# A change to a kernel

A Trainium2 kernel in raw Bass. Each change is traced through the code before it is run; then its result is given, and at the end why.

## The inputs

From the reference program:

~~~python
D_MODEL = 1024
BATCH = 1
SEQ = 512
DEPTH = 1
PLE_DIM = 256
HEAD_DIM = 64
A_Q_HEADS = 8
A_KV_HEADS = 2
A_GROUP = A_Q_HEADS // A_KV_HEADS
A_WINDOW = 128
B_HEADS = 8
B_PATTERNS = ((128, 1), (512, 4), (2048, 16))
N_HEADS_TOTAL = A_Q_HEADS + B_HEADS
A_Q = A_Q_HEADS * HEAD_DIM
A_KV = A_KV_HEADS * HEAD_DIM
B_W = B_HEADS * HEAD_DIM
D_IN = A_Q + 2 * A_KV + 3 * B_W
D_MIX = A_Q + B_W
D_FF = 2816
NUM_BUCKETS = 32
MAX_DISTANCE = 2048
BLOCK = 128
EPS = 1e-6
NEG_INF = -1e30
DEPTH_2 = 2
CTX_LEN = 256
GRID_W = 64
FOURIER_WIDTH = D_MODEL // 4
N_FOURIER_HEADS = 4
FOURIER_HEAD_DIM = FOURIER_WIDTH // N_FOURIER_HEADS
V_HEAD_DIM = 64
QK_NOPE_DIM = 64
QK_ROPE_DIM = 32
QK_HEAD_DIM = QK_NOPE_DIM + QK_ROPE_DIM
N_MLA_HEADS = (D_MODEL - FOURIER_WIDTH) // V_HEAD_DIM
MLA_WIDTH = N_MLA_HEADS * V_HEAD_DIM
Q_LORA_RANK = 384
KV_LORA_RANK = 128
MIX_WIDTH = FOURIER_WIDTH + MLA_WIDTH
IN_PROJ_WIDTH = FOURIER_WIDTH + Q_LORA_RANK + KV_LORA_RANK + QK_ROPE_DIM
def setup_inputs(seed=0):
    out = dict(first_inputs(seed))
    for name, value in second_inputs(seed + 1).items():
        if name != "x":
            out[name + "_2"] = value
    return out
def setup_inputs(seed=0):
    import zlib
    import numpy as np
    out = dict(_drawn_inputs(seed))
    spreads = {}
    factors = {'sinks': 8.0,
     'ffn2_pre_g': 2.878,
     'ffn2_post_g': 4.119,
     'ple_pre_g': 5.462,
     'ctx_2': 7.904,
     'c_ctx_2': 2.847,
     'b_ada_2': 3.662,
     'g_mix_2': 8.0,
     'b_fourier_2': 8.0,
     'g_q_a_2': 8.0,
     'w_q_b_2': 3.04,
     'g_kv_a_2': 8.0,
     'g_ffn_2': 8.0,
     'b_dw_2': 8.0,
     'g_final_2': 2.829}
    for name, (base, spread) in spreads.items():
        noise = np.random.default_rng([zlib.crc32(name.encode()), seed]).standard_normal(out[name].shape)
        drawn = base * np.exp(spread * noise) if base else spread * noise
        out[name] = __import__('jax').numpy.asarray(drawn.astype(out[name].dtype))
    for name, factor in factors.items():
        out[name] = (out[name] * factor).astype(out[name].dtype)
    return out
~~~

## The kernel

This version passes the check below. Parts that the changes do not touch are left out, as marked.

~~~python
from contextlib import ExitStack
import math
import numpy as np
import concourse.bass as bass
from concourse import mybir
F32 = mybir.dt.float32
F32R = mybir.dt.float32r
ALU = mybir.AluOpType
ACT = mybir.ActivationFunctionType
AX_X = mybir.AxisListType.X
P = 128
D = 1024
KD = D // P
TL, TC = 512, 256
DFF = 2816
KF = DFF // P
SLAB = 8 * P
RAW = 2
HL = 4
# ... lines 20 to 25 left out
MLA_H, NOPE, ROPE = 12, 64, 32
MLA_SCALE = (NOPE + ROPE) ** -0.5
NMOD = 48
# ... lines 29 to 67 left out
TW = TL + TC
# ... lines 69 to 71 left out
        self.at, self.n = {}, 0
    def add(self, name, tiles):
        self.at[name] = self.n
# ... lines 75 to 85 left out
    def __init__(self, sem, primed=0):
        self.sem, self.n, self.primed = sem, primed, primed
    def span(self, units):
        s = Span(self.sem, self.n)
        self.n += units
        return s
class Span:
    def __init__(self, sem, base):
        self.sem, self.base = sem, base
    def on(self, k):
        v = self.base + k + 1
        return self.sem, max(v, 0) if isinstance(v, int) else v
# ... lines 98 to 107 left out
def build(nc, d):
    ctx = ExitStack()
    with ctx:
# ... lines 111 to 120 left out
        KB = 1024
# ... lines 122 to 124 left out
        mod = sb("mod", [P, 2, NMOD, 2])
# ... lines 126 to 141 left out
        XN = place["next"]
        xnh = sb("xnh", [P, KD, TL], F32R)
        xnl = sb("xnl", [P, KD, TL], F32R)
        HM = place["next"]
        hmh = sb("hmh", [P, KF, TL], F32R)
        hml = sb("hml", [P, KF, TL], F32R)
        SH = place["next"]
# ... lines 149 to 153 left out
        gate = sb("gate", [P, TL], at=HM + 100 * KB)
# ... lines 155 to 157 left out
        rstd = sb("rstd", [P, TL], at=SH)
        tmp = sb("tmp", [P, 2, TL], at=SH + 2 * KB)
        nt = dict(sq=sb("nt_sq", [P, 4, TL], at=HM + 60 * KB), rstd=rstd, tmp=tmp)
        nt_r2 = dict(nt, rstd=r2)
        fsb = sb("fsb", [P, 4, TL], at=XN)
        pn_ffn = dict(sq=sb("pf_sq", [P, 4, TL], at=XN + 8 * KB), rstd=rstd, tmp=tmp)
        pn_hm = dict(sq=sb("ph_sq", [P, 4, TL], at=HM + 48 * KB), rstd=rstd, tmp=tmp)
        f_hm = sb("f_hm", [P, KD, TL], at=HM + 72 * KB)
# ... lines 166 to 169 left out
        xch = sb("xch", [P, KD, TC], F32R, at=HM + 72 * KB)
        xcl = sb("xcl", [P, KD, TC], F32R, at=HM + 80 * KB)
# ... lines 172 to 193 left out
        nt_c = dict(sq=nt["sq"], rstd=sb("rstd_c", [P, TC], at=HM + 104 * KB), tmp=sb("tmp_c", [P, 2, TC], at=HM + 105 * KB))
# ... lines 195 to 216 left out
        yout = sb("yout", [P, KD, TL], at=XN)
# ... lines 218 to 253 left out
        def col(name, n=0):
            return cols[:, bass.ds(COLS.at[name] + n, 1)]
        hi_done, lo_done, used = r["slab_hi"].span(0), r["slab_lo"].span(0), r["slab_used"].span(0)
# ... lines 257 to 264 left out
        def split_hi(e, s0, i=0):
            if isinstance(i, int) and s0 + BODY * i >= count["slabs"]:
                return
            e.wait_ge(raw_full[s0 % RAW], 16 * (s0 // RAW + 1) + 16 * (BODY // RAW) * i)
            e.wait_ge(*used.on(s0 + BODY * i - HL))
            n = width(s0, i)
            e.activation(whi[:, s0 % HL, 0:n], raw[:, s0 % RAW, 0:n], ACT.Copy).then_inc(hi_done.sem, 1)
        def split_lo(e, s0, i=0):
            if isinstance(i, int) and s0 + BODY * i >= count["slabs"]:
                return
            e.wait_ge(*hi_done.on(s0 + BODY * i))
            n = width(s0, i)
            e.tensor_tensor(wlo[:, s0 % HL, 0:n], raw[:, s0 % RAW, 0:n], whi[:, s0 % HL, 0:n].bitcast(F32),
                            ALU.subtract).then_inc(lo_done.sem, 1)
        def slab(s0):
            return whi[:, s0 % HL, :], wlo[:, s0 % HL, :]
        def ring_act(e, base, n, evac=lambda j, i: None):
            def step(j, i):
                e.wait_ge(*used.on(base + BODY * i + j))
                evac(j, i)
                split_hi(e, base + j + HL, i)
            units(e, n, BODY, step)
        def ring_dve(e, base, n, evac=lambda j, i: None):
            def step(j, i):
                e.wait_ge(*used.on(base + BODY * i + j))
                evac(j, i)
                split_lo(e, base + j + HL, i)
            units(e, n, BODY, step)
        def ring_pe(e, base, n, mms):
            def step(j, i):
                e.wait_ge(*lo_done.on(base + BODY * i + j))
                mms(j, i, *slab(base + j)).then_inc(used.sem, 1)
            units(e, n, BODY, step)
# ... lines 298 to 303 left out
        def dense(e, out, w, acts, T, kb=KD, wait_k=None):
# ... lines 305 to 318 left out
        def keep_busy(e, n, bank):
            for _ in range(n):
                e.matmul(ps[:, bank, :], ones[:], ident[:].unsqueeze(1).broadcast_to([P, 4, P]), start=True, stop=True,
                         skip_group_check=True)
        def load_x(e, c):
            e.dma_start(x[:, 2 * c:2 * c + 2, :], d["xT"][:, 2 * c:2 * c + 2, :]).then_inc(x_full[c], 16)
        class Setup:
# ... lines 326 to 372 left out
            def act_store(self, e, part):
                m, a, b = ((0, 0, 3), (0, 3, 6), (0, 6, 8), (1, 0, 3), (1, 3, 6), (1, 6, 8))[part]
                src = tab[:, 2 * m:2 * m + 2, :].rearrange("p c x -> p (c x)").unsqueeze(1)
# ... lines 376 to 402 left out
        class Norm:
            def __init__(self, srcs, ready, T, dim, t, gain=None, shift=None, outs=None, plain=None, bank=4, order=None,
                         acc=False, fam=""):
# ... lines 406 to 422 left out
            def act_squares(self, e, first=0, last=None):
                for n in range(first, self.n if last is None else last):
                    self.ready(e, n)
                    if n >= 4:
                        e.wait_ge(*(self.adds if self.acc else self.ss).on(n - 4))
                    e.activation(self.square(n), self.srcs[n], ACT.Square).then_inc(self.sq.sem, 1)
# ... lines 429 to 431 left out
            def dve_adds(self, e, first, last):
                for n in range(first, last):
                    e.wait_ge(*self.sq.on(n))
                    if n >= 2:
                        e.wait_ge(*self.adds.on(n - 2))
                    e.tensor_tensor(self.square(0), self.square(0), self.square(n), ALU.add).then_inc(self.adds.sem, 1)
            def pe_sums(self, e):
                for n in (0, self.n - 1):
                    if n == 0:
                        e.wait_ge(*self.adds.on(self.n - 3))
                    else:
                        e.wait_ge(*self.sq.on(n))
                    for b in range(self.T // P):
                        mm = e.matmul(ps[:, self.bank, b:b + 1], self.square(n)[:, b * P:(b + 1) * P], ones[:, 0:1],
                                      start=n == 0 and b == 0, stop=n > 0, skip_group_check=True)
                    mm.then_inc(self.ss.sem, 1)
            def pe_spread(self, e):
                for b in range(self.T // P):
                    e.wait_ge(*self.diag.on(b))
                    mm = e.matmul(ps[:, self.bank, b * P:(b + 1) * P], ones[:], self.t["rstd"][:, b * P:(b + 1) * P],
                                  start=b == 0, stop=True, skip_group_check=True)
                mm.then_inc(self.rs.sem, 1)
            def pe_stats(self, e, first=0, last=None):
                for n in range(first, self.n if last is None else last):
                    e.wait_ge(*self.sq.on(n))
                    e.matmul(ps[:, self.bank, 0:self.T], ones[:], self.t["sq"][:, n % 4, 0:self.T], start=n == 0,
                             stop=n == self.n - 1, skip_group_check=True).then_inc(self.ss.sem, 1)
            def act_std(self, e, half=False):
                f = 4.0 if half else 1.0
                if self.acc:
                    e.wait_ge(*self.ss.on(1))
                    e.activation(self.roots, ps[:, self.bank, 0:self.T // P], ACT.Sqrt,
                                 scale=f / self.dim, bias=eps[:, int(half):int(half) + 1]).then_inc(self.std.sem, 1)
                    return
                e.wait_ge(*self.ss.on(self.n - 1))
                e.activation(self.t["rstd"][:, 0:self.T], ps[:, self.bank, 0:self.T], ACT.Sqrt,
                             scale=f / self.dim, bias=eps[:, int(half):int(half) + 1]).then_inc(self.std.sem, 1)
            def dve_rstd(self, e):
                e.wait_ge(*self.std.on(0))
                if self.acc:
                    e.reciprocal(self.roots, self.roots).then_inc(self.inv.sem, 1)
                    e.wait_ge(*self.inv.on(0))
                    for b in range(self.T // P):
                        e.tensor_scalar(self.t["rstd"][:, b * P:(b + 1) * P], ident[:], self.roots[:, b:b + 1], None,
                                        ALU.mult).then_inc(self.diag.sem, 1)
                    return
                e.reciprocal(self.t["rstd"][:, 0:self.T], self.t["rstd"][:, 0:self.T]).then_inc(self.rs.sem, 1)
# ... lines 479 to 492 left out
            def act_hi(self, e, first=0, last=None):
                for n in range(first, self.n if last is None else last):
                    e.wait_ge(*self.tmp.on(n))
                    e.activation(self.outs[0][:, n, 0:self.T], self.t["tmp"][:, n % 2, 0:self.T], ACT.Identity,
                                 bias=self.shift(n)).then_inc(self.hi.sem, 1)
            def dve_tiles(self, e, first=0, last=None):
                last = self.n if last is None else last
                e.wait_ge(*self.rs.on(0))
                def lo(n):
                    e.wait_ge(*self.hi.on(n))
                    e.scalar_tensor_tensor(out=self.outs[1][:, n, 0:self.T], in0=self.t["tmp"][:, n % 2, 0:self.T],
                                           scalar=self.shift(n), in1=self.outs[0][:, n, 0:self.T].bitcast(F32),
                                           op0=ALU.add, op1=ALU.subtract).then_inc(self.out.sem, 1)
                for n in range(first, last):
                    if n >= 2:
                        e.wait_ge(*self.out.on(n - 2))
                    e.scalar_tensor_tensor(out=self.t["tmp"][:, n % 2, 0:self.T], in0=self.srcs[n],
                                           scalar=self.gain(n), in1=self.inverse,
                                           op0=ALU.mult, op1=ALU.mult).then_inc(self.tmp.sem, 1)
                    if n > first:
                        lo(n - 1)
                lo(last - 1)
            def dve_plain(self, e):
# ... lines 516 to 522 stand in the diff
                self.l, self.first = l, take("ada", NMOD)
                self.prod, self.prod_d = r["prod"].span(NMOD), r["prod_d"].span(NMOD)
                self.acc = r["mod_acc"].span(2 * NMOD)
                self.mod, self.gain = r["mod"].span(1), r["gain"].span(4)
            def pool(self, e):
                e.wait_ge(*setup.silu.on(0))
                def tile(j, i):
                    a = 2 * i + j
                    e.wait_ge(ada_full[j], 16 * (self.first // 2 + 1) + 16 * i)
                    e.wait_ge(*self.acc.on(2 * a - 2))
                    e.tensor_tensor(prod[:], ada[:, j, :], silu_c[:, 0, :], ALU.mult).then_inc(self.prod.sem, 1)
                units(e, NMOD, 2, tile)
            def dve(self, e, a, slot):
                e.wait_ge(*self.prod.on(a))
                e.tensor_tensor(ada[:, slot, :], ada[:, slot, :], silu_c[:, 1, :], ALU.mult).then_inc(self.prod_d.sem, 1)
            def act(self, e, a, slot):
                for v, (done, p_) in enumerate(((self.prod, prod[:]), (self.prod_d, ada[:, slot, :]))):
                    e.wait_ge(*done.on(a))
                    e.activation(p_, p_, ACT.Copy, accum_out=mod[:, self.l, bass.ds(a, 1), v]).then_inc(self.acc.sem, 1)
            def finish(self, e):
                e.wait_ge(*self.acc.on(2 * NMOD - 1))
# ... lines 544 to 556 left out
            def on(self, n):
                sp, k = self.units[n]
                return sp.on(k)
        class PreNorm:
            def __init__(self, stream, ready, gain, shift, post=None, hosted=False, late=False, t=None, bank=4,
                         acc=False, outs=None, fam=""):
                xs, T = stream
                self.late = late
                self.norm = Norm([xs[:, n, 0:T] for n in range(KD)], ready, T, D, t or (nt_r2 if late else nt), gain, shift,
                                 outs or (xnh, xnl), bank=bank, order=post.order if late and post else None, acc=acc,
                                 fam=fam)
# ... lines 568 to 593 left out
            def dve(self, e):
                if self is first_pre:
                    setup.dve_rest(e)
                if self.stats:
                    self.norm.dve_rstd(e)
                if not self.late:
# ... lines 600 to 608 stand in the diff
                self.out = Tiles([(on_dve, order.index(n)) for n in range(KD)])
# ... lines 610 to 623 stand in the diff
            def updates(self, e, first=0, last=KD):
                m = self.norm
                e.wait_ge(*m.rs.on(0))
# ... lines 627 to 634 stand in the diff
                        self.next.dve_scaled(e, at - 2)
                self.add(e, self.order[last - 1])
                if self.next is not None:
                    self.next.dve_scaled(e, KD - 2)
                    self.next.dve_scaled(e, KD - 1)
        class GateUp:
# ... lines 641 to 650 left out
            def pe(self, e):
                T, acts = self.T, (xnh, xnl)
                def mms(j, i, hi, lo):
                    if j % 2 == 0:
                        e.wait_ge(*self.h.on(2 * i + j // 2 - 2))
                    if self.pre.late:
                        if j == 0 and isinstance(i, int):
                            return dense_and_sums(e, ps[:, j, :], (hi, lo), self.pre)
                        mm = dense(e, ps[:, j, :], (hi, lo), acts, T)
                        return mm
                    mm = dense(e, ps[:, j, 0:T], (hi, lo), acts, T,
                               wait_k=(lambda k: e.wait_ge(*self.xn.on(k))) if j == 0 else None)
                    return mm
# ... lines 664 to 673 left out
            def act(self, e):
# ... lines 675 to 679 left out
                def evac(j, i):
                    q, m = j // 2, 2 * i + j // 2
                    if self.conv is None:
                        if j % 2 == 0:
                            e.wait_ge(*self.h.on(m - 1))
                            e.wait_ge(*self.gs.on(m))
                            e.activation(sil[:, 0:T], gate[:], ACT.Silu).then_inc(self.sil.sem, 1)
                        else:
                            split_hi(e, self.base + j + HL, i)
                            hid(m, q)
                        return
                    l = self.conv
                    y, ro, off = (yg, self.yg, 0) if j % 2 == 0 else (yv, self.yv, KF)
                    e.wait_ge(*self.h.on(m - 2))
                    e.activation(y[:, q, 0:T], ps[:, j, 0:T], ACT.Copy, scale=col(f"w_dw1{l}", m + off)) \
                        .then_inc(ro.sem, 1)
                    if j % 2 == 1:
                        e.wait_ge(*self.cg.on(2 * m + 1))
                        e.wait_ge(*self.h.on(m - 1))
                        e.activation(sil[:, 0:T], yg[:, q, 0:T], ACT.Silu, bias=col(f"b_dw{l}", m)) \
                            .then_inc(self.sil.sem, 1)
                        split_hi(e, self.base + j + HL, i)
                        hid(m, q)
# ... lines 703 to 715 left out
            def dve(self, e):
# ... lines 717 to 725 left out
                def lo(m, q):
# ... lines 727 to 741 left out
                def step(j, i):
# ... lines 743 to 746 left out
                    if j % 2 == 1:
                        if self.conv is None:
                            e.tensor_tensor(up[:], ps[:, j, :], r2[:], ALU.mult).then_inc(self.us.sem, 1)
# ... lines 750 to 759 left out
                    else:
                        if self.conv is None:
                            e.wait_ge(*self.sil.on(m - 1))
                            e.tensor_tensor(gate[:], ps[:, j, :], r2[:], ALU.mult).then_inc(self.gs.sem, 1)
                        if self.mods is not None:
                            self.mods.dve(e, BODY * i + j, j % 2)
                        split_lo(e, self.base + j + HL, i)
                if self.pre.late:
# ... lines 768 to 773 stand in the diff
                self.stream = stream
# ... lines 775 to 781 stand in the diff
                for hf in range(2):
                    b = self.base + hf * self.SH
# ... lines 784 to 798 left out
            def pe(self, e):
                T = self.T
                def step(hf, b, j, i, k):
                    e.wait_ge(*lo_done.on(b + BODY * i + j))
# ... lines 803 to 821 left out
            def tile_done(self, e, n):
                if n < KD - 1:
                    e.wait_ge(*self.done.on(n - 4))
                else:
                    e.wait_ge(*used.on(self.base + 2 * self.SH - 1))
            def act(self, e):
# ... lines 828 to 833 stand in the diff
                        for n in range(4):
                            e.activation(fsb[:, n, :], ps[:, self.bank(n), :], ACT.Copy).then_inc(self.fsb.sem, 1)
                        self.post.norm.act_squares(e, 0, 4)
# ... lines 837 to 839 left out
                    if self is ffn1.down and isinstance(k, int) and k < 3:
                        setup.act_store(e, 3 * hf + k)
                self.halves(e, step)
            def update(self, e, hf):
# ... lines 844 to 849 stand in the diff
            def dve(self, e):
# ... lines 851 to 856 stand in the diff
                        self.gu.mods.dve(e, a, a % 2)
                    split_lo(e, b + j + HL, i)
                    if self.gu.mods is not None and hf == 1 and isinstance(k, int) and k == 2:
# ... lines 860 to 865 stand in the diff
                self.l, self.x_norm, self.c_norm = l, x_norm, c_norm
# ... lines 867 to 1022 left out
            def update(self, e, st, n, hf):
                xs, upd, a, b = ((x, self.x_upd, 0, TL), (cx, self.c_upd, TL, TW))[st]
# ... lines 1025 to 1049 left out
        class Ffn:
            def __init__(self, l, pre_gain, post_gain, ready, post, order=tuple(range(KD))):
                self.pre = PreNorm((x, TL), ready, lambda n: col(pre_gain, n), lambda n: col("zero", n), post, late=True)
                gu = self.gu = GateUp(TL, self.pre, mods=Modulation(l))
                down = self.down = Down(TL, gu)
                def f_ready(e, n):
                    if n < 4:
                        e.wait_ge(*down.fsb.on(n))
# ... lines 1058 to 1064 stand in the diff
                self.down.pe(e)
                self.post.pe(e)
# ... lines 1067 to 1078 left out
        class Attention:
# ... lines 1080 to 1169 left out
            def inverse(self, e, u):
# ... lines 1171 to 1243 left out
        class Mixer1:
            EARLY, N, H, STEPS = 5, len(IN1), 16, 18
            BANKS = ((7,), (5,), (2,), (7,), (5,), (2,), (5,), (7,), (2, 5), (2, 5), (7, 5), (7, 5), (7,), (5,), (7,), (7,),
# ... lines 1247 to 1277 left out
            def order(self, h):
# ... lines 1279 to 1343 left out
            def turn(self, e, h):
# ... lines 1345 to 1352 left out
                for b, width in enumerate(self.PT_GROUPS[b_head]):
                    if h > 0 and b < len(self.PT_GROUPS[int(h - 1 >= 8)]):
                        e.wait_ge(*self.lo.on(self.group(h - 1, b)))
                    for kt in range(4):
                        if not lo_col <= at[kt] < lo_col + width:
                            continue
                        for qt in range(kt, 4 if b_head else min(kt + 2, 4)):
                            first, _ = self.keys(h, qt)
                            src = self.p_at(h, qt) + (kt - first) * P
# ... lines 1362 to 1365 left out
            def values(self, e, h):
                b_head, side = int(h >= 8), h % 2
# ... lines 1368 to 1405 left out
            def act_in(self, e, s):
# ... lines 1407 to 1422 left out
                elif j % 2 == 1:
                    for t in range(4):
                        src = ps[:, self.BANKS[s][t // 2], 256 * (t % 2):256 * (t % 2) + 256]
# ... lines 1426 to 1476 left out
            def dve_in(self, e, s):
# ... lines 1478 to 1495 left out
                elif kind == "v" and j % 2 == 1:
                    for t in range(4):
                        src = ps[:, self.BANKS[s][t // 2], 256 * (t % 2):256 * (t % 2) + 256]
# ... lines 1499 to 1514 left out
            def inverse(self, e, h):
# ... lines 1516 to 1550 left out
            def pool(self, e):
# ... lines 1552 to 1560 left out
                for h in range(self.H):
                    e.wait_ge(*self.rinv.on(h))
                    for qt in range(4):
                        _, n = self.keys(h, qt)
                        p_ = sp[h % 2][:, self.p_at(h, qt):self.p_at(h, qt) + n]
                        e.tensor_scalar(p_, p_, stat[:, 2, h % 2, qt:qt + 1], None, ALU.mult).then_inc(self.scl.sem, 1)
                    if h + 2 < 8:
                        self.sink_columns(e, h + 2)
        class OutProj:
            guest = post = own = None
# ... lines 1571 to 1574 left out
            def pe(self, e):
                self.ready(e)
                def mms(j, i, hi, lo):
                    k = BODY * i + j
                    e.wait_ge(*self.out.on(k - 4))
                    return dense(e, ps[:, j, 0:self.T], (hi, lo), self.acts, self.T)
                if self.post is not None:
# ... lines 1582 to 1604 stand in the diff
                        e.wait_ge(*used.on(self.base + n))
                        if n >= 1:
                            self.own.act_squares(e, n - 1, n)
                        if n == KD - 1:
# ... lines 1609 to 1628 stand in the diff
                        .then_inc(self.out.sem, 1)
                    self.post.norm.act_squares(e, n, n + 1)
# ... lines 1631 to 1637 stand in the diff
                    xa = xs[:, bass.ds(n, 1), 0:T].rearrange("p a t -> p (a t)")
                    e.scalar_tensor_tensor(out=xa, in0=ps[:, j % 4, 0:T], scalar=self.gate(n), in1=xa, op0=ALU.mult,
                                           op1=ALU.add).then_inc(self.out.sem, 1)
                if self.own is not None:
                    for n in range(KD):
                        e.wait_ge(*used.on(self.base + n))
                        evac(n, 0)
                        if n == KD - 1:
                            self.own.dve_adds(e, n - 1, n)
                        split_lo(e, self.base + n + HL)
# ... lines 1648 to 1661 stand in the diff
                self.gs = r["gs"].span(KD)
                self.base = take("slabs", 10)
# ... lines 1664 to 1666 left out
            def pe(self, e):
                for n in range(KD):
                    e.wait_ge(*lo_done.on(self.base + n))
                    if n >= 4:
                        e.wait_ge(*self.gs.on(n - 4))
                    if n == 0:
                        dense_and_sums(e, ps[:, 0, :], slab(self.base), self.pre).then_inc(used.sem, 1)
# ... lines 1674 to 1683 stand in the diff
                    for n in range(4):
                        e.wait_ge(*self.gs.on(4 + n))
# ... lines 1686 to 1691 left out
            def act(self, e):
                e.wait_ge(*self.mods.gain.on(3))
                for dst, src in ((cx, d["ctxT"]), (rope, d["rope"])):
                    e.dma_start(dst[:], src).then_inc(s_block2, 16)
                e.dma_start(p_raw[:], d["pT"]).then_inc(s_pload, 16)
                for n in range(KD):
                    e.wait_ge(*self.gs.on(n))
                    e.activation(sg[:, n, :], sg[:, n, :], ACT.Sigmoid).then_inc(self.sg.sem, 1)
                    split_hi(e, self.base + n + HL)
                    if n == 3:
                        e.wait_ge(s_pload, 16)
                        e.activation(ph[:], p_raw[:], ACT.Copy).then_inc(self.p_hi.sem, 1)
                    if n == 2:
                        self.guest.act_squares(e, 0, 4)
                    if n == 4:
                        self.guest.act_squares(e, 4)
                    if n == 6:
                        self.guest.act_std(e)
                for s in range(2):
                    self.guest.act_hi(e, 4 * s, 4 * s + 4)
                    ring_act(e, self.base + KD + s, 1)
            def dve(self, e):
                e.wait_ge(*self.pre.norm.rs.on(0))
                for n in range(KD):
                    e.wait_ge(*used.on(self.base + n))
                    e.tensor_tensor(sg[:, n, :], ps[:, n % 4, :], r2[:], ALU.mult).then_inc(self.gs.sem, 1)
                    split_lo(e, self.base + n + HL)
# ... lines 1719 to 1724 stand in the diff
                    self.guest.dve_tiles(e, 4 * s, 4 * s + 4)
                    for n in range(4):
# ... lines 1727 to 1735 left out
        class LatentIn:
            side = None
# ... lines 1738 to 1747 left out
            def pe(self, e):
# ... lines 1749 to 1752 left out
                for k in range(self.first, 7):
                    s = self.base + k - self.first
                    e.wait_ge(*lo_done.on(s))
# ... lines 1756 to 1766 left out
                            e.wait_ge(*self.fin.on(0))
                        mm = dense(e, ps[:, 0, 0:T], w, acts, T)
# ... lines 1769 to 1775 stand in the diff
                    self.side.norm.act_squares(e, 0, 4)
                for k in range(self.first, 7):
                    s = self.base + k - self.first
                    e.wait_ge(*used.on(s))
                    if k == 1:
                        for t in range(self.tt):
                            e.activation(finh[:, t, :], ps[:, t, 0:256], ACT.Copy).then_inc(self.fin_hi.sem, 1)
                    if 2 <= k < 6:
                        e.activation(cq[:, k - 2, 0:T], ps[:, (5, 6, 7, 4)[k - 2], 0:T], ACT.Copy).then_inc(self.cq.sem, 1)
# ... lines 1785 to 1791 stand in the diff
                for k in range(self.first, 7):
                    s = self.base + k - self.first
                    e.wait_ge(*used.on(s))
                    if k == 1:
                        for t in range(self.tt):
                            e.wait_ge(*self.fin_hi.on(t))
# ... lines 1798 to 1807 stand in the diff
                    rotary_add(e, out, 0, T, self.rot, 0, self.kr)
                else:
                    e.tensor_copy(out, ps[64:96, 0, 0:T]).then_inc(self.kr.sem, 1)
            def act_spread(self, e):
                e.wait_ge(*self.kr.on(0))
                src = k2[64:96, 0:1, self.key0:self.key0 + self.T].broadcast_to([32, MLA_H - 1, self.T])
                e.dma_start(k2[64:96, 1:MLA_H, self.key0:self.key0 + self.T], src).then_inc(s_krope, 16)
        def rotary(e, out, bank, slot, T, rot):
            e.tensor_tensor(rt2[64:96, slot, 0:T], ps[96:128, bank, 0:T], rope[96:128, 0:T], ALU.mult).then_inc(rot.sem, 1)
            e.tensor_tensor(out, ps[64:96, bank, 0:T], rope[64:96, 0:T], ALU.mult).then_inc(rot.sem, 1)
# ... lines 1818 to 1967 left out
        class KVProj:
# ... lines 1969 to 2018 left out
            def act(self, e):
                T, k0 = self.T, self.key0
                for p_ in range(self.PAIRS):
                    self.pair_ready(e, p_)
                    e.activation(k2[0:HD, 2 * p_, k0:k0 + T], ps[0:HD, self.kb[p_], 0:T], ACT.Copy).then_inc(self.a.sem, 1)
# ... lines 2024 to 2026 left out
                for t in range(self.tt):
                    self.tile_ready(e, t)
                    e.activation(v2[:, k0 // P + t, 0:512], ps[:, self.vb[t], :], ACT.Copy).then_inc(self.a.sem, 1)
                split_hi(e, self.base + 1 + HL)
            def dve(self, e):
# ... lines 2032 to 2037 left out
                split_lo(e, self.base + HL)
                for t in range(self.tt):
                    self.tile_ready(e, t)
                    e.tensor_copy(v2[:, k0 // P + t, 512:768], ps[:, self.vb[t] + 1, 0:256]).then_inc(self.v.sem, 1)
# ... lines 2042 to 2058 stand in the diff
        class Keys:
            def __init__(self, l, pre):
# ... lines 2061 to 2083 left out
        class Mixer:
            def __init__(self, l, st, pre, own_pre=True):
# ... lines 2086 to 2104 left out
                def ready(e):
# ... lines 2106 to 2174 left out
        after = lambda sp: (lambda e, n: e.wait_ge(*sp.on(n)))
# ... lines 2176 to 2178 left out
        pre1 = PreNorm((x, TL), after(ffn1.post.out), lambda n: col("attn_pre_g", n), lambda n: col("zero", n), ffn1.post)
        mix1 = Mixer1(pre1.out)
# ... lines 2181 to 2192 stand in the diff
        c_mix = Mixer(0, 1, c_pre, own_pre=False)
        c_mix.inp.side = post2
# ... lines 2195 to 2204 stand in the diff
        c_pre1 = mod_norm(1, 1, 0, after(ffn_both.c_out), t=pn_ffn, acc=True, bank=0)
        x_pre2 = mod_norm(1, 0, 0, after(ffn_both.x_out), t=pn_ar, acc=True, fam="_b")
        ffn_both.c_next, ffn_both.x_next = c_pre1.norm, x_pre2.norm
        c_kv = Keys(1, c_pre1)
        x_mix1 = Mixer(1, 0, x_pre2)
        x_pre3 = mod_norm(1, 0, 1, after(x_mix1.out.out), t=pn_hm, acc=True)
# ... lines 2211 to 2216 stand in the diff
        block = ctx.enter_context(nc.Block())
        @block.sync
        def _(e):
# ... lines 2220 to 2232 left out
            def ada_load(m, a, slot):
                e.wait_ge(*m.acc.on(2 * a - 3))
# ... lines 2235 to 2328 left out
    T = (TL, TC)[st]
# ... lines 2330 to 2351 left out
def weight_stream(i):
# ... lines 2353 to 2363 left out
    def in_parts(gu, down):
        down, m = down.reshape(2, KF // 2, P, SLAB), 0
# ... lines 2366 to 2423 left out
~~~

## The check

Each version is built for the chip and then run in the instruction-level simulator with its race detector on. The run must end, and the outputs must be finite and agree with the reference within bounds. A version can fail by a data race, a semaphore race, a deadlock, NaN or inf, wrong values, a read of memory that it has not written, or a refusal by the build. The simulator fills memory that was never written with NaN and refuses most reads of bytes that still belong to an earlier tile.

## Change 1, to the kernel above

~~~diff
--- before.py
+++ after.py
@@ -516,7 +516,7 @@
                 e.wait_ge(*self.rs.on(0))
                 for n in range(self.n):
                     e.scalar_tensor_tensor(out=self.plain[:, n, 0:self.T], in0=self.srcs[n], scalar=self.gain(n),
-                                           in1=self.t["rstd"][:, 0:self.T], op0=ALU.mult,
+                                           in1=self.inverse, op0=ALU.mult,
                                            op1=ALU.mult).then_inc(self.out.sem, 1)
         class Modulation:
             def __init__(self, l):
@@ -600,9 +600,9 @@
                     self.norm.dve_tiles(e)
         class PostNorm:
             def __init__(self, srcs, ready, t, gain, half, early=0, order=tuple(range(KD)),
-                         sums=0, bank=4):
-                self.sums = sums
-                self.norm = Norm(srcs, ready, TL, D, t, gain, bank=bank)
+                         bank=4, copies=None):
+                self.copies = copies
+                self.norm = Norm(srcs, ready, TL, D, t, gain, bank=bank, acc=True)
                 self.half, self.early, self.gain, self.order, self.next = half, early, gain, order, None
                 self.upd = r["upd"].span(KD)
                 on_dve = r["x"].span(KD)
@@ -610,14 +610,20 @@
             def act(self, e):
                 self.norm.act_squares(e, self.early)
                 self.norm.act_std(e, self.half)
+                if self.copies is not None:
+                    for n in range(4, KD):
+                        e.activation(f_hm[:, n, :], self.norm.srcs[n], ACT.Copy).then_inc(self.copies.sem, 1)
             def add(self, e, n):
                 at = self.order.index(n)
                 e.wait_ge(*self.upd.on(at))
                 e.tensor_tensor(x[:, n, :], x[:, n, :], self.norm.t["tmp"][:, at % 2, :], ALU.add) \
                     .then_inc(self.out.units[n][0].sem, 1)
             def pe(self, e):
-                self.norm.pe_stats(e, self.sums)
-                keep_busy(e, 6, 6)
+                keep_busy(e, 1, 6)
+                self.norm.pe_sums(e)
+                keep_busy(e, 1, 6)
+                self.norm.pe_spread(e)
+                keep_busy(e, 2, 6)
             def dve(self, e):
                 self.norm.dve_rstd(e)
                 self.updates(e)
@@ -627,8 +633,12 @@
                 for at, n in list(enumerate(self.order))[first:last]:
                     if at >= 2:
                         e.wait_ge(*self.out.on(self.order[at - 2]))
-                    e.scalar_tensor_tensor(out=m.t["tmp"][:, at % 2, :], in0=m.srcs[n], scalar=self.gain(n),
-                                           in1=m.t["rstd"][:], op0=ALU.mult, op1=ALU.mult).then_inc(self.upd.sem, 1)
+                    src = m.srcs[n]
+                    if self.copies is not None and n >= 4:
+                        e.wait_ge(*self.copies.on(n))
+                        src = f_hm[:, n, :]
+                    e.scalar_tensor_tensor(out=m.t["tmp"][:, at % 2, :], in0=src, scalar=self.gain(n),
+                                           in1=m.inverse, op0=ALU.mult, op1=ALU.mult).then_inc(self.upd.sem, 1)
                     if at > first:
                         self.add(e, self.order[at - 1])
                     if at >= 2 and self.next is not None:
@@ -768,6 +778,7 @@
                     e.wait_ge(*self.pre.norm.rs.on(0))
                 units(e, 2 * KF, BODY, step)
         class Down:
+            next = None
             SH = KF // 2
             def __init__(self, T, gu, stream=None, gate=None, x_role=None):
                 self.T, self.gu, self.gate = T, gu, gate
@@ -775,7 +786,7 @@
                 self.base = take("slabs", 2 * self.SH)
                 self.done = r["down"].span(3)
                 if gate is None:
-                    self.fsb = r["fsb"].span(4)
+                    self.fsb = r["fsb"].span(KD)
                 else:
                     self.out = r[x_role].span(KD)
             def halves(self, e, step):
@@ -828,6 +839,10 @@
                 def step(hf, b, j, i, k):
                     if self.gate is None and hf == 1 and k == self.SH - 1:
                         self.post.norm.act_squares(e, 4)
+                    if self.next is not None and hf == 1 and k == self.SH - 1:
+                        self.next.act_squares(e, 4)
+                    if self.next is not None and hf == 1 and k == 1:
+                        self.next.act_squares(e, 0, 4)
                     e.wait_ge(*used.on(b + BODY * i + j))
                     split_hi(e, b + j + HL, i)
                     if self.gate is None and hf == 1 and isinstance(k, int) and k == 0:
@@ -844,6 +859,8 @@
                 xs, T = self.stream
                 for n in range(4 * hf, 4 * hf + 4):
                     if hf == 1:
+                        if self.next is not None and n > 4:
+                            self.next.dve_adds(e, n - 1, n)
                         self.tile_done(e, n)
                     e.scalar_tensor_tensor(out=xs[:, n, 0:T], in0=ps[:, self.bank(n), 0:T], scalar=self.gate(n),
                                            in1=xs[:, n, 0:T], op0=ALU.mult, op1=ALU.add).then_inc(self.out.sem, 1)
@@ -851,6 +868,8 @@
                 def step(hf, b, j, i, k):
                     if self.gate is not None and hf == 1 and k == self.SH - 1:
                         self.update(e, 1)
+                    if self.gate is None and hf == 1 and k == self.SH - 1:
+                        self.post.norm.dve_adds(e, 4, KD - 1)
                     e.wait_ge(*used.on(b + BODY * i + j))
                     a = self.mod_tile(hf, k)
                     if a is not None:
@@ -860,6 +879,10 @@
                         self.gu.mods.finish(e)
                     if self.gate is not None and hf == 1 and isinstance(k, int) and k == 0:
                         self.update(e, 0)
+                    if self.gate is None and hf == 1 and k == 1:
+                        self.post.norm.dve_adds(e, 1, 4)
+                    if self.next is not None and hf == 1 and k == 2:
+                        self.next.dve_adds(e, 1, 4)
                 self.halves(e, step)
         class FfnPair:
             def __init__(self, l, x_norm, c_norm):
@@ -1058,7 +1081,8 @@
                     else:
                         down.tile_done(e, n)
                 srcs = [fsb[:, n, :] if n < 4 else ps[:, n - 4, :] for n in range(KD)]
-                self.post = down.post = PostNorm(srcs, f_ready, pn_ffn, lambda n: col(post_gain, n), True, KD, order)
+                self.post = down.post = PostNorm(srcs, f_ready, pn_ffn, lambda n: col(post_gain, n), True, KD, order, bank=5,
+                                                 copies=down.fsb)
             def pe(self, e):
                 self.pre.pe(e)
                 self.gu.pe(e)
@@ -1582,23 +1606,22 @@
                     for n in range(KD):
                         e.wait_ge(*lo_done.on(self.base + n))
                         mms(n % 4, n // 4, *slab(self.base + n)).then_inc(used.sem, 1)
-                        if n >= 1:
-                            self.post.norm.pe_stats(e, n - 1, n)
                     return
                 if self.own is not None:
                     for n in range(KD):
                         e.wait_ge(*lo_done.on(self.base + n))
                         mms(n % 4, n // 4, *slab(self.base + n)).then_inc(used.sem, 1)
-                        if self.guest is not None and n in (1, 3):
-                            self.guest.pe_stats(e, 2 * n - 2, 2 * n + 2)
+                        if self.guest is not None and n == 3:
+                            self.guest.pe_sums(e)
+                        if self.guest is not None and n == 5:
+                            self.guest.pe_spread(e)
                     keep_busy(e, 2, 7)
                     return self.own.pe_sums(e)
-                if self.guest is None:
-                    return ring_pe(e, self.base, KD, mms)
-                for h in range(2):
-                    ring_pe(e, self.base + 4 * h, 4, lambda j, i, hi, lo: mms(j, h, hi, lo))
-                    self.guest.pe_stats(e, 4 * h, 4 * h + 4)
-                keep_busy(e, 6, 6)
+                for n in range(KD):
+                    e.wait_ge(*lo_done.on(self.base + n))
+                    mms(n % 4, n // 4, *slab(self.base + n)).then_inc(used.sem, 1)
+                    if n == KD - 2:
+                        self.guest.pe_sums(e)
             def act(self, e):
                 if self.own is not None:
                     for n in range(KD):
@@ -1609,20 +1632,23 @@
                             self.own.act_squares(e, n)
                         split_hi(e, self.base + n + HL)
                         if self.guest is not None:
-                            if n in (0, 2):
-                                self.guest.act_squares(e, 2 * n, 2 * n + 4)
+                            if n < 2:
+                                self.guest.act_squares(e, 4 * n, 4 * n + 4)
                             if n == 4:
                                 self.guest.act_std(e)
                             if n >= 5:
                                 self.guest.act_hi(e, 3 * n - 15, min(3 * n - 12, KD))
                     return self.own.act_std(e)
                 if self.guest is not None:
-                    for h in range(2):
-                        self.guest.act_squares(e, 4 * h, 4 * h + 4)
-                        ring_act(e, self.base + 4 * h, 4)
-                    return self.guest.act_std(e)
-                if self.gate is not None:
-                    return ring_act(e, self.base, KD)
+                    self.guest.act_squares(e, 0, 2)
+                    for n in range(KD):
+                        e.wait_ge(*used.on(self.base + n))
+                        split_hi(e, self.base + n + HL)
+                        if n < KD - 2:
+                            self.guest.act_squares(e, n + 2, n + 3)
+                        if n == KD - 2:
+                            self.guest.act_std(e)
+                    return
                 for n in range(KD):
                     e.wait_ge(*used.on(self.base + n))
                     e.activation(f_hm[:, n, :], ps[:, n % 4, :], ACT.Identity, bias=col("b_out", n)) \
@@ -1631,7 +1657,12 @@
                     split_hi(e, self.base + n + HL)
             def dve(self, e):
                 if self.gate is None:
-                    return ring_dve(e, self.base, KD)
+                    for n in range(KD):
+                        e.wait_ge(*used.on(self.base + n))
+                        if n >= 2:
+                            self.post.norm.dve_adds(e, n - 1, n)
+                        split_lo(e, self.base + n + HL)
+                    return
                 xs, T = self.stream
                 def evac(j, i):
                     n = BODY * i + j
@@ -1648,14 +1679,21 @@
                         if 2 <= n < KD - 1:
                             self.own.dve_adds(e, n - 1, n)
                         if self.guest is not None:
+                            if n < 2:
+                                self.guest.dve_adds(e, 3 * n + 1, 3 * n + 4)
                             if n == 4:
                                 self.guest.dve_rstd(e)
                             if n >= 5:
                                 self.guest.dve_tiles(e, 3 * n - 15, min(3 * n - 12, KD))
                     return self.own.dve_rstd(e)
-                ring_dve(e, self.base, KD, evac)
-                if self.guest is not None:
-                    self.guest.dve_rstd(e)
+                for n in range(KD):
+                    e.wait_ge(*used.on(self.base + n))
+                    evac(n, 0)
+                    split_lo(e, self.base + n + HL)
+                    if n < KD - 2:
+                        self.guest.dve_adds(e, n + 1, n + 2)
+                    if n == KD - 2:
+                        self.guest.dve_rstd(e)
         class Embed:
             def __init__(self, pre, mods):
                 self.pre, self.mods, self.guest = pre, mods, None
@@ -1674,10 +1712,9 @@
                         self.pre.norm.pe_stats(e, KD - 1)
                     else:
                         dense(e, ps[:, n % 4, :], slab(self.base + n), (xnh, xnl), TL).then_inc(used.sem, 1)
-                    if n == 3:
-                        self.guest.pe_stats(e, 0, 4)
-                    if n == 5:
-                        self.guest.pe_stats(e, 4)
+                    if n == 6:
+                        self.guest.pe_sums(e)
+                self.guest.pe_spread(e)
                 e.wait_ge(*self.p_lo.on(0))
                 for s in range(2):
                     e.wait_ge(*lo_done.on(self.base + KD + s))
@@ -1719,6 +1756,8 @@
                     if n == 3:
                         e.wait_ge(*self.p_hi.on(0))
                         e.tensor_tensor(pl[:], p_raw[:], ph[:].bitcast(F32), ALU.subtract).then_inc(self.p_lo.sem, 1)
+                    if n in (3, 5):
+                        self.guest.dve_adds(e, 1 + 3 * (n // 5), 4 + 3 * (n // 5))
                     if n == 6:
                         self.guest.dve_rstd(e)
                 for s in range(2):
@@ -1769,7 +1808,10 @@
                     mm.then_inc(used.sem, 1)
                     if self.side is not None and k < 2:
                         e.wait_ge(*emb.y.on(KD - 1))
-                        self.side.norm.pe_stats(e, 4 * k, 4 * k + 4)
+                    if self.side is not None and k == 2:
+                        self.side.norm.pe_sums(e)
+                    if self.side is not None and k == 3:
+                        self.side.norm.pe_spread(e)
             def act(self, e):
                 T = self.T
                 if self.side is not None:
@@ -1785,7 +1827,7 @@
                     split_hi(e, s + HL)
                     if self.side is not None and k == 0:
                         self.side.norm.act_squares(e, 4)
-                    if self.side is not None and k == 1:
+                    if self.side is not None and k == 2:
                         self.side.norm.act_std(e)
             def dve(self, e):
                 T = self.T
@@ -1798,10 +1840,12 @@
                             e.tensor_tensor(finl[:, t, :], ps[:, t, 0:256], finh[:, t, :].bitcast(F32),
                                             ALU.subtract).then_inc(self.fin.sem, 1)
                     split_lo(e, s + HL)
-                    if self.side is not None and k == 1:
+                    if self.side is not None and k < 2:
+                        self.side.norm.dve_adds(e, 3 * k + 1, 3 * k + 4)
+                    if self.side is not None and k == 2:
                         self.side.norm.dve_rstd(e)
-                    if self.side is not None and 2 <= k < 6:
-                        self.side.updates(e, 2 * k - 4, 2 * k - 2)
+                    if self.side is not None and 3 <= k < 6:
+                        self.side.updates(e, 3 * k - 9, min(3 * k - 6, KD))
                 out = k2[64:96, 0, self.key0:self.key0 + T]
                 if self.rotate:
                     rotary(e, out, 0, 0, T, self.rot)
@@ -2042,17 +2086,19 @@
                 split_lo(e, self.base + 1 + HL)
         class Final:
             def __init__(self, ready):
-                self.norm = Norm([x[:, n, :] for n in range(KD)], ready, TL, D, nt, lambda n: col("g_final", n),
-                                 plain=yout)
+                self.norm = Norm([x[:, n, :] for n in range(KD)], ready, TL, D, pn_ffn, lambda n: col("g_final", n),
+                                 plain=yout, acc=True)
             def act(self, e):
-                self.norm.act_squares(e)
                 self.norm.act_std(e)
                 for n in range(KD):
                     e.wait_ge(*self.norm.out.on(n))
                     e.dma_start(d["out"][:, n, :], yout[:, n, :]).then_inc(s_out, 16)
                 e.wait_ge(s_out, 16 * KD)
             def pe(self, e):
-                self.norm.pe_stats(e)
+                keep_busy(e, 2, 7)
+                self.norm.pe_sums(e)
+                keep_busy(e, 1, 7)
+                self.norm.pe_spread(e)
             def dve(self, e):
                 self.norm.dve_rstd(e)
                 self.norm.dve_plain(e)
@@ -2181,12 +2227,12 @@
         outp = OutProj(TL, [(q1[:, 2 * c, :], q1[:, 2 * c + 1, :]) for c in range(KD)],
                        lambda e: e.wait_ge(*mix1.o.on(KD - 1)))
         f_tiles = [f_hm[:, n, :] for n in range(KD)]
-        post1 = outp.post = PostNorm(f_tiles, after(outp.out), pn_hm, lambda n: col("attn_post_g", n), False, KD, sums=KD - 1)
+        post1 = outp.post = PostNorm(f_tiles, after(outp.out), pn_hm, lambda n: col("attn_post_g", n), False, KD, bank=5)
         ffn2 = Ffn(1, "ffn2_pre_g", "ffn2_post_g", after(post1.out), post1, (4, 5, 6, 7, 0, 1, 2, 3))
         pre2 = PreNorm((x, TL), after(ffn2.post.out), lambda n: col("ple_pre_g", n), lambda n: col("zero", n), ffn2.post, late=True)
         emb = Embed(pre2, ffn2.gu.mods)
         c_pre = PreNorm((cx, TC), lambda e, n: e.wait_ge(s_block2, 32), lambda n: gains[:, 0, 1, 0, n:n + 1],
-                        lambda n: mod[:, 0, n, 1:2], t=nt_c, bank=5)
+                        lambda n: mod[:, 0, n, 1:2], t=nt_c, bank=5, acc=True)
         emb.guest = c_pre.norm
         post2 = PostNorm([f_e[:, n, :] for n in range(KD)], after(emb.y), pn_hm, lambda n: col("ple_post_g", n), False,
                          bank=3)
@@ -2195,10 +2241,10 @@
         def mod_norm(l, st, w, ready, **kw):
             return PreNorm(((x, TL), (cx, TC))[st], ready, lambda n: gains[:, l, st, w, n:n + 1],
                            lambda n: mod[:, l, 24 * w + n, st:st + 1], hosted=True, **kw)
-        x_pre0 = mod_norm(0, 0, 0, after(post2.out))
+        x_pre0 = mod_norm(0, 0, 0, after(post2.out), acc=True)
         c_mix.out.guest = x_pre0.norm
         x_mix0 = Mixer(0, 0, x_pre0)
-        c_pre0 = mod_norm(0, 1, 1, after(c_mix.out.out), outs=(xch, xcl), bank=5, fam="_b")
+        c_pre0 = mod_norm(0, 1, 1, after(c_mix.out.out), outs=(xch, xcl), bank=5, acc=True, fam="_b")
         x_pre1 = mod_norm(0, 0, 1, after(x_mix0.out.out), t=pn_hm, acc=True)
         x_mix0.out.guest, x_mix0.out.own = c_pre0.norm, x_pre1.norm
         ffn_both = FfnPair(0, x_pre1.norm, c_pre0.norm)
@@ -2211,6 +2257,7 @@
         x_mix1.out.own = x_pre3.norm
         x_ffn1 = LatentFfn(1, x_pre3)
         last = Final(after(x_ffn1.down.out))
+        x_ffn1.down.next = last.norm
         assert count["ada"] == 2 * NMOD, count
         take("slabs", HL)
         assert count["slabs"] == d["n_slabs"], count
~~~

### Trace

1. Hunks in order.
 - `dve_plain`: `in1` becomes `self.inverse`.
 - `PostNorm`: always `acc=True`. `pe` runs `pe_sums` and `pe_spread` with `keep_busy` on bank 6. ACT copies tiles 4..7 into `f_hm`, and `updates` reads the copies and `m.inverse`.
 - `Down`: gains `next`, `fsb` becomes `span(KD)`, and squares and adds are placed at k = 1, 2 and 10 of half 1.
 - `Ffn`: post norm on bank 5 with `copies=down.fsb`.
 - `OutProj`: sums replace stats in pe, act and dve.
 - `Embed`: guest adds at n = 3 and 5, sums at n = 6, then spread.
 - `LatentIn`: side adds at k = 0 and 1, sums at k = 2, spread at k = 3, updates from k = 3.
 - `Final`: moves to `pn_ffn`, with its squares moved into `Down`.
 - Construction: banks and `acc=True` for post1, c_pre, x_pre0 and c_pre0; `x_ffn1.down.next = last.norm`.

2. Counting of `adds`. `dve_adds` makes one increment per n, starting at n = 1. So `adds.on(0)` means add 1 is done, and `adds.on(k)` means add k+1. `pe_sums` waits `adds.on(self.n - 3)`, which is on(5), or add 6, for eight tiles. In `act_squares`, `e.wait_ge(*(self.adds if self.acc else self.ss).on(n - 4))` makes square 4 wait for add 1, square 5 for add 2, square 6 for add 3 and square 7 for add 4. Every placement below must have ACT reach square 7 without withholding something that DVE needs before add 4.

3. Operands of the new norm in `PostNorm`. `inverse` is defined in omitted lines; `pe_spread` writes the spread values to `ps[:, self.bank, ...]`, so with `acc` it is presumably a PSUM operand. The Trainium skill's PSUM page allows a VectorE instruction at most one tensor input from PSUM. The `Ffn` sources 4..7 are in PSUM, and the new copies move them to `f_hm` first. Increments 0..3 of `fsb` come from the evacuation and 4..7 from the copies, so `copies.on(n)` for n = 4..7 names the right ones. This holds.

4. Bytes of the copies. `f_hm` starts at HM+72 KB with 2 KB per tile, so tiles 4..7 occupy HM+80..88 KB. `hmh` takes 44 KB and `hml` HM+44..88 KB, so the copies land on `hml` tiles 18..21. Are those still read by the down matmuls? ACT issues the copies after `act_std`, which waits `ss.on(1)`. PE increments that after all of `down.pe`, and the skill's TensorE page says matmuls complete in program order. The overwrite is ordered. Whether a later load lands there before DVE reads the copies depends on omitted allocations.

5. `Ffn` down half. ACT squares 0..3 at k = 0, after that step's `split_hi`. DVE adds 1..3 at k = 1. At k = 10 both `act_squares(e, 4)` and `dve_adds(e, 4, KD - 1)` stand before that step's `used` wait and split. Square 7 waits for add 4, which DVE can make from square 4. Slab 10 was split at k = 6, so PE can finish. No cycle.

6. `Down.next` for `Final`. Squares 0..3 precede the wait at k = 1, and adds 1..3 come at k = 2. In `update(e, 1)`, n = 5 performs add 4 before evacuating tile 5. Square 4 needs only tile 4, so ACT and DVE advance alternately, and square 7 finds add 4 done. `pf_sq` covers XN+8..16 KB, under `yout` tiles 4..7. `dve_plain` waits `rs`, incremented after both sums on PE, so that overlay is ordered.

7. `OutProj` with guest x_pre0. ACT makes square n+2 after split n. DVE makes add n+1 after its own split n. Square 7 at n = 5 needs add 4, made at DVE n = 3. PE reaches sums at n = 6 with add 6 made at DVE n = 5. Closed.

8. `OutProj` with guest and own (x_mix0). ACT n = 1 runs `split_hi` and then squares 4..7. DVE n = 1 runs `split_lo`, which needs that same `split_hi`, already issued, and then adds 4..6. No cycle. Both norms use the `rstd` tile; the own diagonals are written after `dve_tiles`, which waits the guest's `rs`, incremented by the last spread matmul. Closed.

9. `Embed` on ACT. For each n the order is: `e.wait_ge(*self.gs.on(n))`, sigmoid, `split_hi(e, self.base + n + HL)`, then the guest work. With HL = 4, ACT n = 4 splits slab base+8, then calls `self.guest.act_squares(e, 4)`, covering squares 4..7. Slab base+9 is split only at ACT n = 5, behind those squares.

10. `Embed` on DVE. Each n waits `used`, writes `sg`, then runs `split_lo(e, self.base + n + HL)`, then the new `if n in (3, 5): self.guest.dve_adds(e, 1 + 3 * (n // 5), 4 + 3 * (n // 5))`. At n = 3 this is adds 1, 2 and 3. At n = 5 it is adds 4, 5 and 6, standing after `split_lo(base + 9)`.

11. Do these two orders close? After DVE n = 3, `adds.on(0..2)` are met, so ACT performs squares 4, 5 and 6. Square 7 waits `adds.on(3)`, add 4. DVE passes n = 4, since `split_lo(base + 8)` finds hi slab base+8 done. At n = 5, PE has finished slab base+5, whose halves were split at n = 1. DVE writes `sg` 5 and enters `split_lo(base + 9)`, which waits `hi_done.on(base + 9)`. That increment comes from ACT n = 5, and ACT stands at square 7 in n = 4. ACT waits for add 4, which is behind DVE's wait, and DVE waits for hi slab base+9, which is behind ACT's wait.

12. Could anything else satisfy either wait? c_pre is built with `acc=True` and has KD tiles, so square 7 does take the `adds` wait. `hi_done` is incremented only in `split_hi`, in slab order, and base+9 is a real slab, since `self.base = take("slabs", 10)`. The skill's PSUM page says the ScalarE and VectorE queues are strict FIFO, so neither engine can step past its wait. The wait is circular on every schedule.

13. `LatentIn` side norm. ACT k = 0 runs `split_hi` and then `act_squares(e, 4)`. DVE makes adds 1..3 at k = 0 and adds 4..6 at k = 1, after `split_lo(e, s + HL)` of k = 1. That split needs ACT's k = 1 `split_hi`, while ACT at k = 0 waits in square 7 for add 4. The same cycle appears in the instance that has a side, provided its first k is 0, which an omitted line sets. It comes later than the one in `Embed`.

14. Weighing. The first certain fault is in `Embed`: ACT at guest square 7 inside n = 4, DVE at `split_lo(base + 9)` inside n = 5. `LatentIn` repeats the pattern afterwards. The reuse of `f_hm` bytes remains an unproved possibility that rests on omitted allocations. The forecast is a deadlock.

Verdict before the run: it deadlocks (chance of passing: 4 in 100).

### Result

The version deadlocked.

~~~text
DeadlockException: Deadlock detected!
simulate(): machine quiescent with 24 timeline(s) still parked — deadlock:
  Core 0: DVE waits for ACT, ACT waits for DVE.
  The program has branches, so an instruction said to be still to come may never run.
  Core 0: DVE is stuck at I-15989 (TensorTensor, kernel.py:277): slab_hi (Sem118) is 167 and must be >= 168. ACT I-12771 (Activation, kernel.py:271) would add 1, but comes 3 instructions after I-12766, where ACT is stuck; 141 more instructions would add to it.
  Core 0: ACT is stuck at I-12766 (Activation, kernel.py:428): acc (Sem144) is 21 and must be >= 22. DVE I-15992 (TensorTensor, kernel.py:437) would add 1, but comes 2 instructions after I-15989, where DVE is stuck; 38 
~~~

## Trying a fix

Step 11 found this: DVE's `split_lo` needs `slab_hi` 168 and has 167; ACT's square 7 needs `acc` 22 and has 21. Step 13's twin in `LatentIn` is mended too. Both repairs put squares 4..7 and adds 4..6 behind the same slab's splits.

~~~diff
--- before.py
+++ after.py
@@ -1757,6 +1757,6 @@
                         e.wait_ge(*self.p_hi.on(0))
                         e.tensor_tensor(pl[:], p_raw[:], ph[:].bitcast(F32), ALU.subtract).then_inc(self.p_lo.sem, 1)
-                    if n in (3, 5):
-                        self.guest.dve_adds(e, 1 + 3 * (n // 5), 4 + 3 * (n // 5))
+                    if n in (3, 4):
+                        self.guest.dve_adds(e, 1 + 3 * (n // 4), 4 + 3 * (n // 4))
                     if n == 6:
                         self.guest.dve_rstd(e)
@@ -1826,5 +1826,5 @@
                         e.activation(cq[:, k - 2, 0:T], ps[:, (5, 6, 7, 4)[k - 2], 0:T], ACT.Copy).then_inc(self.cq.sem, 1)
                     split_hi(e, s + HL)
-                    if self.side is not None and k == 0:
+                    if self.side is not None and k == 1:
                         self.side.norm.act_squares(e, 4)
                     if self.side is not None and k == 2:
~~~

Add 4 now follows only `split_lo(base + 8)` in `Embed`, whose high half ACT issues before square 4. In `LatentIn` both engines issue their k = 1 split first, and the sums wait until k = 2. Counts stay the same. The open risk is PSUM: `inverse` likely keeps bank 5 live into the second part of `Embed` and bank 3 through the updates, and left-out matmuls may write there. The remaining printed hosts appear closed, so a pass is likelier. Chance of passing: 75 in 100.

The patched version passed the check.

The run confirms that the `Embed` cycle is gone and that no second stall or reported race follows; the patched version was not run on a chip. It cures the fault and keeps the sums. In `LatentIn`, squares 4..7 lose their place at k = 0, where only square 7 was blocked. That hunk was not tested alone. The PSUM risk in the forecast was a guess at left-out lines; the check found no fault there.

## Why change 1 failed

The deciding rule is the code's wait order, with the strict FIFO queues named in step 12: neither engine can pass its own unmet wait to reach the instruction that would release the other. By that rule a chip would hang too (not run).

Before the change `c_pre` lacked `acc=True`, so these squares waited for `ss`. PE's `pe_stats(e, 0, 4)` at n = 3 supplied it from the squares, without waiting for any DVE add.

The trace in hindsight. Steps 9 to 12 decided it, and the message confirms both ends of their cycle. Step 13's second cycle in `LatentIn` is real by the printed lines: the version before the change made squares 4..7 only at k = 0 and passed, so that instance does start there. DVE would stop in it even before the split that step 13 names, at `e.wait_ge(*self.fin_hi.on(t))`, which ACT raises only in its k = 1 turn, behind square 7. The failing run did not reach it, and the patched version removes it. Steps 3 and 4 rested on left-out lines, `inverse` and the allocations over `f_hm`. The patched version keeps both unchanged and passes, so the check found no fault there; that settles nothing about the chip.

To carry over. When a change adds or moves a wait between in-order engines, list the queues turn by turn. A wait may stand ahead of the instruction that releases another engine, but it must not itself depend, directly or through a third engine, on an instruction behind the wait that is to be released.
